# A change to a kernel

A Trainium2 kernel in Tile. Each change is traced through the code before it is run; then its result is given, and at the end why.

## The inputs

From the reference program:

~~~python
D_MODEL = 2048
BATCH = 1
SEQ = 256
DEPTH = 1
D_MIX = D_MODEL
HEAD_DIM = 128
N_Q_HEADS = 8
N_KV_HEADS = 2
GROUP = N_Q_HEADS // N_KV_HEADS
ATTN_W = N_Q_HEADS * HEAD_DIM
LRU_W = D_MIX - ATTN_W
LRU_BLOCKS = 8
LRU_BW = LRU_W // LRU_BLOCKS
LRU_C = 8.0
CONV_W = 4
CONV_LEFT = 2
D_FF = 5632
PLE_DIM = 256
GRID_W = 64
ROPE_THETA = 10000.0
AXIS_DIM = HEAD_DIM // 2
Q_BLOCK = 128
EPS = 1e-6
IN_COLS = ATTN_W + 2 * N_KV_HEADS * HEAD_DIM + 2 * LRU_W
kernel_name = "hymba_style_bidir_attn_rglru_macaron_layer"
_drawn_inputs = setup_inputs
def setup_inputs(seed: int = 0) -> dict:
    key = jax.random.key(seed)
    ks = jax.random.split(key, 32)
    f32 = jnp.float32
    def w(k, shape, fan_in, gain=1.0):
        return jax.random.normal(k, shape, f32) * (gain * fan_in ** -0.5)
    def gain(k, shape):
        return jnp.ones(shape, f32) + 0.01 * jax.random.normal(k, shape, f32)
    a0 = jax.random.uniform(ks[20], (DEPTH, 2, LRU_W), f32, 0.9, 0.999)
    sg = a0 ** (1.0 / LRU_C)
    lam = jnp.log(sg) - jnp.log1p(-sg)
    return {
        "x": jax.random.normal(ks[0], (BATCH, SEQ, D_MODEL), f32),
        "p": jax.random.normal(ks[1], (DEPTH, BATCH, SEQ, PLE_DIM), f32),
        "norm_ffn1": gain(ks[2], (DEPTH, D_MODEL)),
        "w1_ffn1": w(ks[3], (DEPTH, D_MODEL, D_FF), D_MODEL),
        "w3_ffn1": w(ks[4], (DEPTH, D_MODEL, D_FF), D_MODEL),
        "w2_ffn1": w(ks[5], (DEPTH, D_FF, D_MODEL), D_FF),
        "norm_mix": gain(ks[6], (DEPTH, D_MODEL)),
        "w_in": w(ks[7], (DEPTH, D_MODEL, IN_COLS), D_MODEL),
        "q_norm": gain(ks[8], (DEPTH, HEAD_DIM)),
        "k_norm": gain(ks[9], (DEPTH, HEAD_DIM)),
        "conv_w": w(ks[10], (DEPTH, CONV_W, LRU_W), CONV_W),
        "conv_b": 0.01 * jax.random.normal(ks[11], (DEPTH, LRU_W), f32),
        "lru_wa": w(ks[12], (DEPTH, 2, LRU_BLOCKS, LRU_BW, LRU_BW), LRU_BW),
        "lru_ba": 0.01 * jax.random.normal(ks[13], (DEPTH, 2, LRU_BLOCKS, LRU_BW), f32),
        "lru_wi": w(ks[14], (DEPTH, 2, LRU_BLOCKS, LRU_BW, LRU_BW), LRU_BW),
        "lru_bi": 0.01 * jax.random.normal(ks[15], (DEPTH, 2, LRU_BLOCKS, LRU_BW), f32),
        "lru_lambda": lam,
        "w_out": w(ks[16], (DEPTH, D_MIX, D_MODEL), D_MIX),
        "norm_ffn2": gain(ks[17], (DEPTH, D_MODEL)),
        "w1_ffn2": w(ks[18], (DEPTH, D_MODEL, D_FF), D_MODEL),
        "w3_ffn2": w(ks[19], (DEPTH, D_MODEL, D_FF), D_MODEL),
        "w2_ffn2": w(ks[21], (DEPTH, D_FF, D_MODEL), D_FF),
        "norm_ple": gain(ks[22], (DEPTH, D_MODEL)),
        "w_ple_gate": w(ks[23], (DEPTH, D_MODEL, D_MODEL), D_MODEL),
        "w_ple_proj": w(ks[24], (DEPTH, PLE_DIM, D_MODEL), PLE_DIM),
        "norm_final": gain(ks[25], (D_MODEL,)),
    }
def setup_inputs(seed=0):
    import zlib
    import numpy as np
    out = dict(_drawn_inputs(seed))
    spreads = {}
    factors = {'norm_ffn1': 8.0,
     'norm_mix': 8.0,
     'q_norm': 35.146,
     'k_norm': 35.557,
     'lru_ba': 64.0,
     'lru_bi': 49.407,
     'norm_ffn2': 200.0,
     'norm_ple': 200.0,
     'norm_final': 161.505,
     'p': 29.903,
     'conv_b': 8.0,
     'w_ple_gate': 46.456,
     'w_ple_proj': 29.737}
    for name, (base, spread) in spreads.items():
        noise = np.random.default_rng([zlib.crc32(name.encode()), seed]).standard_normal(out[name].shape)
        drawn = base * np.exp(spread * noise) if base else spread * noise
        out[name] = __import__('jax').numpy.asarray(drawn.astype(out[name].dtype))
    for name, factor in factors.items():
        out[name] = (out[name] * factor).astype(out[name].dtype)
    return out
~~~

## The kernel

This version passes the check below.

~~~python
import math
from contextlib import contextmanager
import numpy as np
import concourse.bass as bass
import concourse.tile as tile
from concourse import mybir
from concourse.masks import make_identity
from concourse._compat import with_exitstack
F32 = mybir.dt.float32
F32R = mybir.dt.float32r
AF = mybir.ActivationFunctionType
ALU = mybir.AluOpType
AX = mybir.AxisListType
PSUM = bass.MemoryType.PSUM
P = 128
D = 2048
S = 256
NH = S // P
FF = 5632
C = 512
NKD = D // P
NFC = FF // C
EPS = 1e-6
HD = 128
GRID_W = 64
THETA = 10000.0
O_G1, O_GM, O_G2, O_GP = 0, 16, 32, 48
O_BA, O_BI, O_LAM, O_CW, O_CB = 64, 80, 96, 112, 144
N_PAR = 152
@with_exitstack
def hymba_layer(ctx, tc, xT, x, pT, w1a, w3a, w2a, win, lruw, wout, w1b, w3b, w2b,
                wgate, wple, par, qkg, rope, gfin, out):
    nc = tc.nc
    const = ctx.enter_context(tc.tile_pool(name="const", bufs=1))
    wraw = ctx.enter_context(tc.tile_pool(name="wraw", bufs=3))
    wspl = ctx.enter_context(tc.tile_pool(name="wspl", bufs=4))
    act = ctx.enter_context(tc.tile_pool(name="act", bufs=4))
    mid = ctx.enter_context(tc.tile_pool(name="mid", bufs=19))
    tok = ctx.enter_context(tc.tile_pool(name="tok", bufs=7))
    sml = ctx.enter_context(tc.tile_pool(name="sml", bufs=4))
    acc = ctx.enter_context(tc.tile_pool(name="acc", bufs=5, space=PSUM))
    trp = ctx.enter_context(tc.tile_pool(name="trp", bufs=3, space=PSUM))
    def f32(ap):
        return ap.bitcast(F32)
    def flat(ap):
        return ap.rearrange("p a b -> p (a b)")
    def split(src, hi, lo):
        nc.scalar.copy(hi, src)
        nc.vector.tensor_tensor(lo, src, f32(hi), op=ALU.subtract)
    def split_gain(src, gain, hi, lo):
        nc.scalar.activation(hi, src, AF.Copy, scale=gain)
        nc.vector.scalar_tensor_tensor(lo, src, gain, f32(hi), op0=ALU.mult, op1=ALU.subtract)
    def wtiles(src, nk, step=4):
        step = min(step, nk)
        raw = wraw.tile([P, 4, C], F32, tag="raw", name="raw")
        for j in range(0, nk, step):
            nc.sync.dma_start(raw[:, j:j + step, :], src[:, j * C:(j + step) * C].rearrange(
                "p (k n) -> p k n", n=C))
        got = []
        for j in range(0, nk, 2):
            hi = wspl.tile([P, 2, C], F32R, tag="whi", name="whi")
            lo = wspl.tile([P, 2, C], F32R, tag="wlo", name="wlo")
            for i in range(0, 2, min(step, 2)):
                e = i + min(step, 2)
                split(raw[:, j + i:j + e, :], hi[:, i:e, :], lo[:, i:e, :])
            got += [(hi[:, 0, :], lo[:, 0, :]), (hi[:, 1, :], lo[:, 1, :])]
        return got
    @contextmanager
    def later(n):
        at = tc.cur_priority
        tc.cur_priority = at + n
        yield
        tc.cur_priority = at
    def mm3(ps, ah, al, wh, wl, first, last):
        nc.tensor.matmul(ps, lhsT=ah, rhs=wh, start=first, stop=False)
        nc.tensor.matmul(ps, lhsT=ah, rhs=wl, start=False, stop=False)
        nc.tensor.matmul(ps, lhsT=al, rhs=wh, start=False, stop=last)
    def proj(aT, srcs, nk=4, steps=(4, 4, 4, 4)):
        ps = [acc.tile([P, C], F32, tag="acc", name="acc") for _ in range(NH)]
        n = len(srcs)
        for g in range(n):
            if callable(aT[g]):
                aT[g] = aT[g]()
            hi, lo = aT[g]
            ws = wtiles(srcs[g], nk, steps[g % 4])
            for k in range(nk):
                for h in range(NH):
                    cols = slice(h * P, (h + 1) * P)
                    mm3(ps[h], hi[:, k, cols], lo[:, k, cols], *ws[k],
                        first=(g == 0 and k == 0), last=(g == n - 1 and k == nk - 1))
        return ps
    def act_pair(pool, tag):
        return (pool.tile([P, 4, S], F32R, tag=f"{tag}", name=f"{tag}_hi"),
                pool.tile([P, 4, S], F32R, tag=f"{tag}", name=f"{tag}_lo"))
    def act_pair2(tag):
        return (act.tile([P, 4, S], F32R, tag=f"{tag}_hi", name=f"{tag}_hi"),
                act.tile([P, 4, S], F32R, tag=f"{tag}_lo", name=f"{tag}_lo"))
    par_sb = const.tile([P, N_PAR], F32, name="par_sb")
    def first_act(g):
        def make():
            xr = mid.tile([P, 4, S], F32, tag="mid", name="xr")
            step = 2 if g == 0 else 4
            hi, lo = act_pair2("aT")
            for k in range(0, 4, step):
                nc.sync.dma_start(flat(xr[:, k:k + step, :]), xT[g, :, k * S:(k + step) * S])
                if g == 0 and k == 0:
                    nc.sync.dma_start(par_sb, par)
            for k in range(4):
                split_gain(xr[:, k, :], par_sb[:, O_G1 + 4 * g + k:O_G1 + 4 * g + k + 1],
                           hi[:, k, :], lo[:, k, :])
            return hi, lo
        return make
    a1 = [first_act(g) for g in range(4)]
    x_sb = const.tile([P, NH, D], F32, name="x_sb")
    ident = const.tile([P, P], F32, name="ident")
    make_identity(nc, ident)
    mhalf = const.tile([P, 8], F32, name="mhalf")
    nc.gpsimd.memset(mhalf, -0.5)
    def rsqrt(dst, ssum, n, width):
        v = sml.tile([P, 8], F32, tag="rs_v", name="rs_v")[:, :width]
        nc.vector.tensor_scalar(v, ssum, 1.0 / n, EPS, op0=ALU.mult, op1=ALU.add)
        nc.gpsimd.tensor_tensor(dst, v, mhalf[:, :width], op=ALU.pow)
    def square_sum(dst, src):
        junk = tok.tile([P, C], F32, tag="tok", name="junk")
        nc.scalar.activation(junk, src, AF.Square, accum_out=dst)
    def new_ssq():
        return sml.tile([P, NH, 4], F32, tag="ssq", name="ssq", bufs=2)
    def inv_rms(ssq):
        s = sml.tile([P, NH], F32, tag="ssum", name="ssum", bufs=2)
        nc.vector.reduce_sum(s, ssq, axis=AX.X)
        r = sml.tile([P, NH], F32, tag="inv", name="inv", bufs=2)
        rsqrt(r, s, D, NH)
        return r
    def transpose_into(blocks, evac):
        for b in range(2):
            ps = trp.tile([P, 2, S], F32, tag="tr", name="tr")
            for j in range(2):
                for h in range(NH):
                    nc.tensor.transpose(ps[:, j, h * P:(h + 1) * P],
                                        blocks[h][:, (2 * b + j) * P:(2 * b + j + 1) * P], ident)
            evac(b, ps)
    def residual(ps, n, scale):
        for h in range(NH):
            xs = x_sb[:, h, n * C:(n + 1) * C]
            nc.vector.scalar_tensor_tensor(xs, ps[h], scale, xs, op0=ALU.mult, op1=ALU.add)
    def next_act(n, gain_at, ssq):
        hi, lo = act_pair2("aT")
        def evac(b, ps):
            for j in range(2):
                k = 2 * b + j
                at = gain_at + 4 * n + k
                split_gain(ps[:, j, :], par_sb[:, at:at + 1], hi[:, k, :], lo[:, k, :])
        blocks = [x_sb[:, h, n * C:(n + 1) * C] for h in range(NH)]
        transpose_into(blocks, evac)
        for h in range(NH):
            square_sum(ssq[:, h, n:n + 1], blocks[h])
        return hi, lo
    def ffn(aT, norm, w1, w3, w2, gain_at, steps):
        r = None
        for part, (c0, c1) in enumerate(((0, 6), (6, NFC))):
            hT = []
            for c in range(c0, c1):
                pg = proj(aT, [w1[c, g] for g in range(4)], steps=steps if c == 0 else (4, 4, 4, 4))
                if r is None:
                    r = norm()
                sg = []
                for h in range(NH):
                    s = tok.tile([P, C], F32, tag="tok", name="sg")
                    nc.scalar.activation(s, pg[h], AF.Silu, scale=r[:, h:h + 1])
                    sg.append(s)
                pu = proj(aT, [w3[c, g] for g in range(4)])
                hs = []
                for h in range(NH):
                    t = tok.tile([P, C], F32, tag="tok", name="hs")
                    nc.vector.scalar_tensor_tensor(t, pu[h], r[:, h:h + 1], sg[h],
                                                   op0=ALU.mult, op1=ALU.mult)
                    hs.append(t)
                hi, lo = act_pair(mid, "mid")
                transpose_into(hs, lambda b, ps: split(
                    ps, hi[:, 2 * b:2 * b + 2, :], lo[:, 2 * b:2 * b + 2, :]))
                hT.append((hi, lo))
            done = part == 1
            nxt = []
            ssq = new_ssq() if done else None
            for n in range(4):
                ps = proj(hT, [w2[n, g] for g in range(c0, c1)])
                residual(ps, n, 0.5)
                if done:
                    nxt.append(next_act(n, gain_at, ssq))
        return nxt, inv_rms(ssq)
    def first_norm():
        for h in range(NH):
            nc.sync.dma_start(x_sb[:, h, :], x[h * P:(h + 1) * P, :])
        ssq = new_ssq()
        for h in range(NH):
            for n in range(4):
                square_sum(ssq[:, h, n:n + 1], x_sb[:, h, n * C:(n + 1) * C])
        return inv_rms(ssq)
    am, rm = ffn(a1, first_norm, w1a, w3a, w2a, O_GM, (1, 2, 4, 4))
    early = tc.cur_priority
    tc.cur_priority = early - 2000
    qkg_sb = tok.tile([P, C], F32, tag="tok", name="qkg_sb").rearrange("p (a d) -> p a d", d=HD)
    nc.sync.dma_start(qkg_sb, qkg.rearrange("p (a d) -> p a d", d=HD))
    rope_sb = tok.tile([P, C], F32, tag="tok", name="rope_sb")
    nc.sync.dma_start(rope_sb, rope)
    rope_sb = rope_sb.rearrange("p (a h d) -> p a h d", a=2, d=HD)
    tabs = const.tile([P, 2, 2, NH, HD], F32, name="tabs")
    for m in range(2):
        for t in range(2):
            for h in range(NH):
                nc.vector.tensor_mul(tabs[:, m, t, h, :], rope_sb[:, t, h, :], qkg_sb[:, 2 * m + t, :])
    cneg = const.tile([P, 16], F32, name="cneg")
    lam = par_sb[:, O_LAM:O_LAM + 16]
    t0 = sml.tile([P, 16], F32, tag="l0", name="l0", bufs=1)
    t1 = sml.tile([P, 16], F32, tag="l1", name="l1", bufs=1)
    t2 = sml.tile([P, 16], F32, tag="l2", name="l2", bufs=1)
    neg = sml.tile([P, 16], F32, tag="l3", name="l3", bufs=1)
    nc.vector.tensor_scalar(neg, lam, -1.0, None, op0=ALU.mult)
    nc.vector.tensor_tensor(t0, lam, neg, op=ALU.min)
    nc.scalar.activation(t0, t0, AF.Exp)
    nc.vector.tensor_scalar(t1, t0, 2.0, None, op0=ALU.add)
    nc.vector.reciprocal(t1, t1)
    nc.vector.tensor_mul(t0, t0, t1)
    nc.vector.tensor_mul(t1, t0, t0)
    nc.vector.tensor_scalar(t2, t1, 1.0 / 17, 1.0 / 15, op0=ALU.mult, op1=ALU.add)
    for k in (13, 11, 9, 7, 5, 3, 1):
        nc.vector.tensor_mul(t2, t2, t1)
        nc.vector.tensor_scalar(t2, t2, 1.0 / k, None, op0=ALU.add)
    nc.vector.tensor_mul(t2, t2, t0)
    nc.vector.tensor_scalar(neg, neg, 0.0, None, op0=ALU.max)
    nc.vector.scalar_tensor_tensor(t2, t2, 2.0, neg, op0=ALU.mult, op1=ALU.add)
    nc.vector.tensor_scalar(cneg, t2, -8.0, None, op0=ALU.mult)
    chalf = const.tile([P, 16], F32, name="chalf")
    nc.vector.tensor_scalar(chalf, t2, 4.0, None, op0=ALU.mult)
    tc.cur_priority = early
    def mtile(name):
        return mid.tile([P, 4, S], F32, tag="mid", name=name)
    uc, ucs = [], []
    for g in range(2):
        pu = proj(am, [win[3 + g, k] for k in range(4)])
        us = []
        for h in range(NH):
            t = tok.tile([P, C], F32, tag="tok", name="us")
            nc.scalar.activation(t, pu[h], AF.Copy, scale=rm[:, h:h + 1])
            us.append(t)
        u = mtile("uc")
        def conv(b, ps, u=u, g=g):
            for j in range(2):
                k = 2 * b + j
                blk = 4 * g + k
                def w(tap):
                    at = O_CW + 8 * tap + blk
                    return par_sb[:, at:at + 1]
                o, i = u[:, k, :], ps[:, j, :]
                nc.scalar.activation(o, i, AF.Identity, scale=w(2),
                                     bias=par_sb[:, O_CB + blk:O_CB + blk + 1])
                for tap, so, si in ((0, slice(2, S), slice(0, S - 2)),
                                    (1, slice(1, S), slice(0, S - 1)),
                                    (3, slice(0, S - 1), slice(1, S))):
                    nc.vector.scalar_tensor_tensor(o[:, so], i[:, si], w(tap), o[:, so],
                                                   op0=ALU.mult, op1=ALU.add)
        transpose_into(us, conv)
        hi, lo = act_pair(mid, "mid")
        split(u, hi, lo)
        uc.append(u)
        ucs.append((hi, lo))
    hsum = [None, None]
    def gates(d):
        raw = wraw.tile([P, 4, C], F32, tag="raw", name="raw")
        nc.sync.dma_start(raw, lruw[d].rearrange("p (k n) -> p k n", n=C))
        ws = []
        for m in range(2):
            hi = mid.tile([P, 2, C], F32R, tag="mid", name="gw_hi")
            lo = mid.tile([P, 2, C], F32R, tag="mid", name="gw_lo")
            split(raw[:, 2 * m:2 * m + 2, :], hi, lo)
            ws.append((hi, lo))
        made = []
        for g in range(2):
            hi, lo = ucs[g]
            for m in range(2):
                o = mtile("gate")
                wh, wl = ws[m][0][:, g, :], ws[m][1][:, g, :]
                for b in range(2):
                    ps = trp.tile([P, 2, S], F32, tag="tr", name="tr")
                    for j in range(2):
                        k = 2 * b + j
                        wc = slice(k * P, (k + 1) * P)
                        mm3(ps[:, j, :], wh[:, wc], wl[:, wc], hi[:, k, :], lo[:, k, :], True, True)
                    for j in range(2):
                        k = 2 * b + j
                        at = (O_BA, O_BI)[m] + 8 * d + 4 * g + k
                        nc.scalar.activation(o[:, k, :], ps[:, j, :], AF.Sigmoid,
                                             bias=par_sb[:, at:at + 1])
                made.append(o)
        for g in range(2):
            t, i = made[2 * g:2 * g + 2]
            a = mtile("a")
            for k in range(4):
                at = 8 * d + 4 * g + k
                nc.scalar.activation(a[:, k, :], t[:, k, :], AF.Exp, scale=cneg[:, at:at + 1])
                nc.scalar.activation(t[:, k, :], t[:, k, :], AF.Tanh, scale=chalf[:, at:at + 1])
            made.append(a)
        for g in range(2):
            t, i = made[2 * g:2 * g + 2]
            a = made[4 + g]
            nc.scalar.activation(flat(t), flat(t), AF.Sqrt)
            nc.gpsimd.tensor_tensor(flat(i), flat(i), flat(uc[g]), op=ALU.mult)
            nc.vector.scalar_tensor_tensor(flat(t), flat(a), 1.0, flat(t), op0=ALU.add, op1=ALU.mult)
            nc.vector.tensor_mul(flat(t), flat(t), flat(i))
            for k in range(4):
                rev = slice(None, None, -1) if d else slice(None)
                nc.vector.tensor_tensor_scan(i[:, k, rev], a[:, k, rev], t[:, k, rev], 0.0,
                                             op0=ALU.mult, op1=ALU.add)
            if d:
                nc.gpsimd.tensor_tensor(flat(i), flat(i), flat(hsum[g]), op=ALU.add)
            hsum[g] = i
    with later(100):
        gates(0)
    with later(220):
        gates(1)
    def head_rms(src, nh, half):
        ss = sml.tile([P, 4], F32, tag="qss", name="qss")[:, :nh]
        junk = tok.tile([P, C], F32, tag="tok", name="junk")
        for i in range(nh):
            nc.scalar.activation(junk[:, i * HD:(i + 1) * HD], src[:, i * HD:(i + 1) * HD],
                                 AF.Square, accum_out=ss[:, i:i + 1])
        rs = sml.tile([P, 4], F32, tag="qrs", name="qrs")[:, :nh]
        rsqrt(rs, ss, HD, nh)
        return rs
    def rotate(src, nh, half, m):
        sv = src.rearrange("p (h d) -> p h d", d=HD)
        w = nh * HD
        sq = tok.tile([P, C], F32, tag="tok", name="sq")[:, :w].rearrange("p (h d) -> p h d", d=HD)
        cb = tabs[:, m, 0, half, :].unsqueeze(1).broadcast_to([P, nh, HD])
        sb = tabs[:, m, 1, half, :].unsqueeze(1).broadcast_to([P, nh, HD])
        for e in range(2):
            nc.vector.tensor_tensor(sq[:, :, e::2], sv[:, :, 1 - e::2], sb[:, :, e::2], op=ALU.mult)
        nc.vector.tensor_tensor(sv, sv, cb, op=ALU.mult)
        nc.vector.tensor_tensor(sv, sv, sq, op=ALU.add)
        return src
    kv = []
    pkv = proj(am, [win[2, k] for k in range(4)])
    kro = []
    for h in range(NH):
        t = tok.tile([P, C], F32, tag="kv", name="kv", bufs=2)
        nc.scalar.activation(t, pkv[h], AF.Copy, scale=rm[:, h:h + 1])
        kv.append(t)
        rs = head_rms(t[:, 0:2 * HD], 2, h)
        for j in range(2):
            nc.vector.tensor_scalar(t[:, j * HD:(j + 1) * HD], t[:, j * HD:(j + 1) * HD],
                                    rs[:, j:j + 1], None, op0=ALU.mult)
        kro.append(rotate(t[:, 0:2 * HD], 2, h, 1))
    kT = mtile("kT")[:, 0:2, :]
    ps = trp.tile([P, 2, S], F32, tag="tr", name="tr")
    for j in range(2):
        for h in range(NH):
            nc.tensor.transpose(ps[:, j, h * P:(h + 1) * P], kro[h][:, j * P:(j + 1) * P], ident)
    nc.scalar.copy(kT, ps)
    scale = 1.0 / math.sqrt(HD)
    mixT = []
    for qc in range(2):
        pq = proj(am, [win[qc, k] for k in range(4)])
        qro, qsc = [], []
        for h in range(NH):
            t = tok.tile([P, C], F32, tag="tok", name="qs")
            nc.scalar.activation(t, pq[h], AF.Copy, scale=rm[:, h:h + 1])
            rs = head_rms(t, 4, h)
            qs = sml.tile([P, 4], F32, tag="qsc", name="qsc")
            nc.vector.tensor_scalar(qs, rs, scale, None, op0=ALU.mult)
            qsc.append(qs)
            qro.append(rotate(t, 4, h, 0))
        qT = mtile("qT")
        transpose_into(qro, lambda b, ps: nc.scalar.copy(qT[:, 2 * b:2 * b + 2, :], ps))
        hi, lo = act_pair(mid, "mid")
        for hp in range(2):
            pn = []
            for h in range(NH):
                ps = trp.tile([P, 2, S], F32, tag="tr", name="tr")
                for j in range(2):
                    nc.tensor.matmul(ps[:, j, :], lhsT=qT[:, 2 * hp + j, h * P:(h + 1) * P],
                                     rhs=kT[:, qc, :], start=True, stop=True)
                st = sml.tile([P, 4, 2], F32, tag="st", name="st")
                nc.vector.reduce_max(st[:, 0, :], ps, axis=AX.X)
                hq = qsc[h][:, 2 * hp:2 * hp + 2]
                nc.vector.scalar_tensor_tensor(st[:, 1, :], st[:, 0, :], -1.0, hq,
                                               op0=ALU.mult, op1=ALU.mult)
                pt = tok.tile([P, C], F32, tag="tok", name="pt").rearrange("p (j s) -> p j s", s=S)
                for j in range(2):
                    nc.scalar.activation(pt[:, j, :], ps[:, j, :], AF.Exp, scale=hq[:, j:j + 1],
                                         bias=st[:, 1, j:j + 1], accum_out=st[:, 2, j:j + 1])
                nc.vector.reciprocal(st[:, 3, :], st[:, 2, :])
                for j in range(2):
                    nc.vector.tensor_scalar(pt[:, j, :], pt[:, j, :], st[:, 3, j:j + 1], None,
                                            op0=ALU.mult)
                pn.append(pt)
            po = trp.tile([P, 2, S], F32, tag="tr", name="po")
            for j in range(2):
                ps = trp.tile([P, 2, S], F32, tag="tr", name="tr")
                for sb in range(2):
                    for h in range(NH):
                        nc.tensor.transpose(ps[:, sb, h * P:(h + 1) * P],
                                            pn[h][:, j, sb * P:(sb + 1) * P], ident)
                pT_sb = tok.tile([P, C], F32, tag="tok", name="pT_sb").rearrange("p (j s) -> p j s", s=S)
                nc.scalar.copy(pT_sb, ps)
                for sb in range(2):
                    nc.tensor.matmul(po[:, j, :], lhsT=kv[sb][:, (2 + qc) * HD:(3 + qc) * HD],
                                     rhs=pT_sb[:, sb, :], start=sb == 0, stop=sb == 1)
            split(po, hi[:, 2 * hp:2 * hp + 2, :], lo[:, 2 * hp:2 * hp + 2, :])
        mixT.append((hi, lo))
    for g in range(2):
        py = proj(am, [win[5 + g, k] for k in range(4)])
        ys = []
        for h in range(NH):
            t = tok.tile([P, C], F32, tag="tok", name="ys")
            nc.scalar.activation(t, py[h], AF.Gelu_apprx_tanh, scale=rm[:, h:h + 1])
            ys.append(t)
        hi, lo = act_pair(mid, "mid")
        hs = hsum[g]
        def times(b, ps, hs=hs, hi=hi, lo=lo):
            part = hs[:, 2 * b:2 * b + 2, :]
            nc.vector.tensor_tensor(part, ps, part, op=ALU.mult)
            split(part, hi[:, 2 * b:2 * b + 2, :], lo[:, 2 * b:2 * b + 2, :])
        transpose_into(ys, times)
        mixT.append((hi, lo))
    a2, ssq2 = [], new_ssq()
    for n in range(4):
        ps = proj(mixT, [wout[n, g] for g in range(4)])
        residual(ps, n, 1.0)
        a2.append(next_act(n, O_G2, ssq2))
    r2 = inv_rms(ssq2)
    ap, rp = ffn(a2, lambda: r2, w1b, w3b, w2b, O_GP, (4, 4, 4, 4))
    pr = wraw.tile([P, 4, C], F32, tag="raw", name="raw")
    nc.sync.dma_start(pr[:, 0, :], pT)
    pp = mid.tile([P, 4, S], F32R, tag="mid", name="pp")
    split(pr[:, 0, :].rearrange("p (k t) -> p k t", t=S), pp[:, 0:2, :], pp[:, 2:4, :])
    gf = []
    for n in range(2):
        t = mtile("gf")
        nc.sync.dma_start(flat(t), gfin[n * 1024:(n + 1) * 1024].partition_broadcast(P))
        gf += [flat(t[:, 0:2, :]), flat(t[:, 2:4, :])]
    ssq3 = new_ssq()
    def embed(n):
        pe = []
        for ps in proj([(pp[:, 0:2, :], pp[:, 2:4, :])], [wple[n]], nk=2):
            t = tok.tile([P, C], F32, tag="tok", name="pe")
            nc.scalar.copy(t, ps)
            pe.append(t)
        return pe
    def gated(n, h, ps, pe):
        xs = x_sb[:, h, n * C:(n + 1) * C]
        s = tok.tile([P, C], F32, tag="tok", name="gs")
        nc.scalar.activation(s, ps, AF.Sigmoid, scale=rp[:, h:h + 1])
        nc.vector.tensor_mul(s, s, pe)
        nc.vector.tensor_add(xs, xs, s)
        square_sum(ssq3[:, h, n:n + 1], xs)
        return xs
    for n in range(3):
        pe = embed(n)
        pg = proj(ap, [wgate[n, g] for g in range(4)])
        for h in range(NH):
            xs = gated(n, h, pg[h], pe[h])
            nc.vector.tensor_mul(xs, xs, gf[n])
    pe = embed(3)
    held = []
    for g in range(4):
        raw = wraw.tile([P, 4, C], F32, tag="raw", name="raw")
        nc.sync.dma_start(raw, wgate[3, g].rearrange("p (k n) -> p k n", n=C))
        for j in range(0, 4, 2):
            hi = mid.tile([P, 2, C], F32R, tag="mid", name="wh_hi")
            lo = mid.tile([P, 2, C], F32R, tag="mid", name="wh_lo")
            split(raw[:, j:j + 2, :], hi, lo)
            held += [(hi[:, 0, :], lo[:, 0, :]), (hi[:, 1, :], lo[:, 1, :])]
    for h in range(NH):
        ps = acc.tile([P, C], F32, tag="acc", name="acc")
        for k in range(NKD):
            hi, lo = ap[k // 4]
            cols = slice(h * P, (h + 1) * P)
            mm3(ps, hi[:, k % 4, cols], lo[:, k % 4, cols], *held[k], first=k == 0, last=k == NKD - 1)
        xs = gated(3, h, ps, pe[h])
        ss = sml.tile([P, 1], F32, tag="fss", name="fss")
        nc.vector.reduce_sum(ss, ssq3[:, h, :], axis=AX.X)
        rf = sml.tile([P, 1], F32, tag="frs", name="frs")
        rsqrt(rf, ss, D, 1)
        for n in (3, 0, 1, 2):
            xs = x_sb[:, h, n * C:(n + 1) * C]
            if n == 3:
                nc.vector.scalar_tensor_tensor(xs, xs, rf, gf[3], op0=ALU.mult, op1=ALU.mult)
            elif n == 2:
                nc.vector.tensor_scalar(xs, xs, rf, None, op0=ALU.mult)
            else:
                nc.scalar.activation(xs, xs, AF.Copy, scale=rf)
            nc.sync.dma_start(out[h * P:(h + 1) * P, n * C:(n + 1) * C], xs)
def _tiles(w, kg=4):
    k, n = w.shape
    t = w.reshape(k // (kg * P), kg, P, n // C, C).transpose(3, 0, 2, 1, 4)
    return np.ascontiguousarray(t).reshape(n // C, k // (kg * P), P, kg * C)
def _cols(v):
    return np.ascontiguousarray(v.reshape(-1, P).T)
def _rope_tables():
    f = np.float32
    rows = S // GRID_W
    r = np.repeat(np.arange(rows, dtype=f), GRID_W)
    c = np.tile(np.arange(GRID_W, dtype=f), rows)
    ax = HD // 2
    inv = np.power(f(THETA), -np.arange(0, ax, 2, dtype=f) / f(ax)).astype(f)
    ang = np.concatenate([r[:, None] * inv, c[:, None] * inv], axis=-1).astype(f)
    cos, sin = np.cos(ang), np.sin(ang)
    cf = np.repeat(cos, 2, axis=-1)
    sf = np.stack([-sin, sin], axis=-1).reshape(S, HD)
    both = np.stack([cf, sf]).reshape(2, NH, P, HD).transpose(2, 0, 1, 3)
    return np.ascontiguousarray(both.reshape(P, 2 * NH * HD).astype(f))
def kernel(x, p, norm_ffn1, w1_ffn1, w3_ffn1, w2_ffn1, norm_mix, w_in, q_norm, k_norm,
           conv_w, conv_b, lru_wa, lru_ba, lru_wi, lru_bi, lru_lambda, w_out,
           norm_ffn2, w1_ffn2, w3_ffn2, w2_ffn2, norm_ple, w_ple_gate, w_ple_proj, norm_final):
    import concourse.bacc as bacc
    from concourse.bass_utils import run_bass_kernel_spmd
    A = np.asarray
    x0 = A(x)[0]
    lru = np.stack([A(lru_wa)[0], A(lru_wi)[0]]).reshape(2, 2, 2, 4, P, P)
    lru = np.ascontiguousarray(lru.transpose(1, 4, 0, 2, 3, 5)).reshape(2, P, 4 * C)
    par = np.concatenate([_cols(A(v)[0]) for v in (norm_ffn1, norm_mix, norm_ffn2, norm_ple, lru_ba,
                                                   lru_bi, lru_lambda, conv_w, conv_b)], axis=1)
    def swapped(v):
        return v.reshape(-1, 2)[:, ::-1].reshape(-1)
    qn, kn = A(q_norm)[0], A(k_norm)[0]
    qkg = np.concatenate([qn, swapped(qn), kn, swapped(kn)])
    arrays = {
        "xT": np.ascontiguousarray(x0.T.reshape(4, 4, P, S).transpose(0, 2, 1, 3)).reshape(4, P, 4 * S),
        "x": x0,
        "pT": np.ascontiguousarray(A(p)[0, 0].T.reshape(2, P, S).transpose(1, 0, 2)).reshape(P, 2 * S),
        "w1a": _tiles(A(w1_ffn1)[0]), "w3a": _tiles(A(w3_ffn1)[0]), "w2a": _tiles(A(w2_ffn1)[0]),
        "win": _tiles(A(w_in)[0]),
        "lruw": lru,
        "wout": _tiles(A(w_out)[0]),
        "w1b": _tiles(A(w1_ffn2)[0]), "w3b": _tiles(A(w3_ffn2)[0]), "w2b": _tiles(A(w2_ffn2)[0]),
        "wgate": _tiles(A(w_ple_gate)[0]),
        "wple": _tiles(A(w_ple_proj)[0], 2)[:, 0],
        "par": par,
        "qkg": np.broadcast_to(qkg, (P, 4 * HD)),
        "rope": _rope_tables(),
        "gfin": A(norm_final),
    }
    nc = bacc.Bacc("TRN2", target_bir_lowering=False, num_devices=1)
    sent, args = {}, []
    for name, a in arrays.items():
        a = np.ascontiguousarray(a)
        sent[f"in_{name}"] = a
        args.append(nc.dram_tensor(f"in_{name}", a.shape, mybir.dt.from_np(a.dtype), kind="ExternalInput").ap())
    args.append(nc.dram_tensor("out_0", (S, D), F32, kind="ExternalOutput").ap())
    with tile.TileContext(nc, schedule_with_timeline_sim=True) as tc:
        hymba_layer(tc, *args)
    r = run_bass_kernel_spmd(nc, [sent], core_ids=[0])
    return r.results[0]["out_0"].reshape(1, S, D)
~~~

## The check

Each version is built for the chip and then run in the instruction-level simulator with its race detector on. The run must end, and the outputs must be finite and agree with the reference within bounds. A version can fail by a data race, a semaphore race, a deadlock, NaN or inf, wrong values, a read of memory that it has not written, or a refusal by the build. The simulator fills memory that was never written with NaN and refuses most reads of bytes that still belong to an earlier tile. Tile gives a tile its slot at its first write; tiles of one tag take their slots in the order in which the code first writes them, while other ready work may be reordered; a deadlock over slots is found when the kernel is built.

## Change 1, to the kernel above

~~~diff
--- before.py
+++ after.py
@@ -27,6 +27,7 @@
 O_G1, O_GM, O_G2, O_GP = 0, 16, 32, 48
 O_BA, O_BI, O_LAM, O_CW, O_CB = 64, 80, 96, 112, 144
 N_PAR = 152
+LATER = 60
 @with_exitstack
 def hymba_layer(ctx, tc, xT, x, pT, w1a, w3a, w2a, win, lruw, wout, w1b, w3b, w2b,
                 wgate, wple, par, qkg, rope, gfin, out):
@@ -50,11 +51,12 @@
     def split_gain(src, gain, hi, lo):
         nc.scalar.activation(hi, src, AF.Copy, scale=gain)
         nc.vector.scalar_tensor_tensor(lo, src, gain, f32(hi), op0=ALU.mult, op1=ALU.subtract)
+    newest = [None]
     def wtiles(src, nk, step=4):
         step = min(step, nk)
         raw = wraw.tile([P, 4, C], F32, tag="raw", name="raw")
         for j in range(0, nk, step):
-            nc.sync.dma_start(raw[:, j:j + step, :], src[:, j * C:(j + step) * C].rearrange(
+            newest[0] = nc.sync.dma_start(raw[:, j:j + step, :], src[:, j * C:(j + step) * C].rearrange(
                 "p (k n) -> p k n", n=C))
         got = []
         for j in range(0, nk, 2):
@@ -230,21 +232,12 @@
     nc.vector.tensor_scalar(neg, neg, 0.0, None, op0=ALU.max)
     nc.vector.scalar_tensor_tensor(t2, t2, 2.0, neg, op0=ALU.mult, op1=ALU.add)
     nc.vector.tensor_scalar(cneg, t2, -8.0, None, op0=ALU.mult)
-    chalf = const.tile([P, 16], F32, name="chalf")
-    nc.vector.tensor_scalar(chalf, t2, 4.0, None, op0=ALU.mult)
     tc.cur_priority = early
     def mtile(name):
         return mid.tile([P, 4, S], F32, tag="mid", name=name)
-    uc, ucs = [], []
-    for g in range(2):
-        pu = proj(am, [win[3 + g, k] for k in range(4)])
-        us = []
-        for h in range(NH):
-            t = tok.tile([P, C], F32, tag="tok", name="us")
-            nc.scalar.activation(t, pu[h], AF.Copy, scale=rm[:, h:h + 1])
-            us.append(t)
+    def conv(us):
         u = mtile("uc")
-        def conv(b, ps, u=u, g=g):
+        def taps(b, ps):
             for j in range(2):
                 k = 2 * b + j
                 blk = 4 * g + k
@@ -259,65 +252,69 @@
                                     (3, slice(0, S - 1), slice(1, S))):
                     nc.vector.scalar_tensor_tensor(o[:, so], i[:, si], w(tap), o[:, so],
                                                    op0=ALU.mult, op1=ALU.add)
-        transpose_into(us, conv)
+        transpose_into(us, taps)
         hi, lo = act_pair(mid, "mid")
         split(u, hi, lo)
-        uc.append(u)
-        ucs.append((hi, lo))
-    hsum = [None, None]
-    def gates(d):
+        return u, hi, lo
+    def scans(g, u, hi, lo):
         raw = wraw.tile([P, 4, C], F32, tag="raw", name="raw")
-        nc.sync.dma_start(raw, lruw[d].rearrange("p (k n) -> p k n", n=C))
-        ws = []
-        for m in range(2):
-            hi = mid.tile([P, 2, C], F32R, tag="mid", name="gw_hi")
-            lo = mid.tile([P, 2, C], F32R, tag="mid", name="gw_lo")
-            split(raw[:, 2 * m:2 * m + 2, :], hi, lo)
-            ws.append((hi, lo))
-        made = []
-        for g in range(2):
-            hi, lo = ucs[g]
+        load = nc.sync.dma_start(raw, lruw[g].rearrange("p (k n) -> p k n", n=C))
+        tc.add_manual_dep(load.ins, newest[0].ins.name, mybir.DependencyInfo(
+            mybir.DependencyClass.NoSync, mybir.DependencyReason.DATA), reason="loads in order")
+        r, i = [], []
+        for d in range(2):
+            wh = mid.tile([P, 2, C], F32R, tag="mid", name="gw_hi")
+            wl = mid.tile([P, 2, C], F32R, tag="mid", name="gw_lo")
+            split(raw[:, 2 * d:2 * d + 2, :], wh, wl)
             for m in range(2):
                 o = mtile("gate")
-                wh, wl = ws[m][0][:, g, :], ws[m][1][:, g, :]
                 for b in range(2):
                     ps = trp.tile([P, 2, S], F32, tag="tr", name="tr")
                     for j in range(2):
                         k = 2 * b + j
                         wc = slice(k * P, (k + 1) * P)
-                        mm3(ps[:, j, :], wh[:, wc], wl[:, wc], hi[:, k, :], lo[:, k, :], True, True)
+                        mm3(ps[:, j, :], wh[:, m, wc], wl[:, m, wc], hi[:, k, :], lo[:, k, :],
+                            True, True)
                     for j in range(2):
                         k = 2 * b + j
                         at = (O_BA, O_BI)[m] + 8 * d + 4 * g + k
                         nc.scalar.activation(o[:, k, :], ps[:, j, :], AF.Sigmoid,
                                              bias=par_sb[:, at:at + 1])
-                made.append(o)
-        for g in range(2):
-            t, i = made[2 * g:2 * g + 2]
-            a = mtile("a")
-            for k in range(4):
-                at = 8 * d + 4 * g + k
-                nc.scalar.activation(a[:, k, :], t[:, k, :], AF.Exp, scale=cneg[:, at:at + 1])
-                nc.scalar.activation(t[:, k, :], t[:, k, :], AF.Tanh, scale=chalf[:, at:at + 1])
-            made.append(a)
-        for g in range(2):
-            t, i = made[2 * g:2 * g + 2]
-            a = made[4 + g]
-            nc.scalar.activation(flat(t), flat(t), AF.Sqrt)
-            nc.gpsimd.tensor_tensor(flat(i), flat(i), flat(uc[g]), op=ALU.mult)
-            nc.vector.scalar_tensor_tensor(flat(t), flat(a), 1.0, flat(t), op0=ALU.add, op1=ALU.mult)
-            nc.vector.tensor_mul(flat(t), flat(t), flat(i))
+                (r, i)[m].append(o)
+        a = []
+        for d in range(2):
+            t = mtile("a")
+            cb = cneg[:, 8 * d + 4 * g:8 * d + 4 * g + 4].unsqueeze(2).broadcast_to([P, 4, S])
+            nc.gpsimd.tensor_tensor(r[d], r[d], cb, op=ALU.mult)
+            nc.scalar.activation(flat(t), flat(r[d]), AF.Exp)
+            nc.scalar.activation(flat(r[d]), flat(r[d]), AF.Tanh, scale=-0.5)
+            a.append(t)
+        for d in range(2):
+            nc.scalar.activation(flat(r[d]), flat(r[d]), AF.Sqrt)
+            nc.gpsimd.tensor_tensor(flat(i[d]), flat(i[d]), flat(u), op=ALU.mult)
+            nc.vector.scalar_tensor_tensor(flat(r[d]), flat(a[d]), 1.0, flat(r[d]),
+                                           op0=ALU.add, op1=ALU.mult)
+            nc.vector.tensor_mul(flat(r[d]), flat(r[d]), flat(i[d]))
             for k in range(4):
                 rev = slice(None, None, -1) if d else slice(None)
-                nc.vector.tensor_tensor_scan(i[:, k, rev], a[:, k, rev], t[:, k, rev], 0.0,
+                nc.vector.tensor_tensor_scan(i[d][:, k, rev], a[d][:, k, rev], r[d][:, k, rev], 0.0,
                                              op0=ALU.mult, op1=ALU.add)
-            if d:
-                nc.gpsimd.tensor_tensor(flat(i), flat(i), flat(hsum[g]), op=ALU.add)
-            hsum[g] = i
-    with later(100):
-        gates(0)
-    with later(220):
-        gates(1)
+        nc.gpsimd.tensor_tensor(flat(i[0]), flat(i[0]), flat(i[1]), op=ALU.add)
+        return i[0]
+    def token_major(ps, func):
+        got = []
+        for h in range(NH):
+            t = tok.tile([P, C], F32, tag="tok", name="us")
+            nc.scalar.activation(t, ps[h], func, scale=rm[:, h:h + 1])
+            got.append(t)
+        return got
+    ucs, hsum = [], []
+    for g in range(2):
+        us = token_major(proj(am, [win[3 + g, k] for k in range(4)]), AF.Copy)
+        if g:
+            with later(LATER):
+                hsum.append(scans(0, *ucs[0]))
+        ucs.append(conv(us))
     def head_rms(src, nh, half):
         ss = sml.tile([P, 4], F32, tag="qss", name="qss")[:, :nh]
         junk = tok.tile([P, C], F32, tag="tok", name="junk")
@@ -356,6 +353,8 @@
         for h in range(NH):
             nc.tensor.transpose(ps[:, j, h * P:(h + 1) * P], kro[h][:, j * P:(j + 1) * P], ident)
     nc.scalar.copy(kT, ps)
+    with later(LATER):
+        hsum.append(scans(1, *ucs[1]))
     scale = 1.0 / math.sqrt(HD)
     mixT = []
     for qc in range(2):
@@ -408,12 +407,7 @@
             split(po, hi[:, 2 * hp:2 * hp + 2, :], lo[:, 2 * hp:2 * hp + 2, :])
         mixT.append((hi, lo))
     for g in range(2):
-        py = proj(am, [win[5 + g, k] for k in range(4)])
-        ys = []
-        for h in range(NH):
-            t = tok.tile([P, C], F32, tag="tok", name="ys")
-            nc.scalar.activation(t, py[h], AF.Gelu_apprx_tanh, scale=rm[:, h:h + 1])
-            ys.append(t)
+        ys = token_major(proj(am, [win[5 + g, k] for k in range(4)]), AF.Gelu_apprx_tanh)
         hi, lo = act_pair(mid, "mid")
         hs = hsum[g]
         def times(b, ps, hs=hs, hi=hi, lo=lo):
@@ -517,7 +511,7 @@
     A = np.asarray
     x0 = A(x)[0]
     lru = np.stack([A(lru_wa)[0], A(lru_wi)[0]]).reshape(2, 2, 2, 4, P, P)
-    lru = np.ascontiguousarray(lru.transpose(1, 4, 0, 2, 3, 5)).reshape(2, P, 4 * C)
+    lru = np.ascontiguousarray(lru.transpose(2, 4, 1, 0, 3, 5)).reshape(2, P, 4 * C)
     par = np.concatenate([_cols(A(v)[0]) for v in (norm_ffn1, norm_mix, norm_ffn2, norm_ple, lru_ba,
                                                    lru_bi, lru_lambda, conv_w, conv_b)], axis=1)
     def swapped(v):
~~~

### Trace

1. The hunks, in order.
 - New constant `LATER = 60`.
 - `newest = [None]`; `wtiles` keeps its last `dma_start` (tag `raw`, 3 slots).
 - `chalf` goes (const pool, 64 bytes a partition).
 - `conv(us)` replaces the inline convolution (tags `mid`, `tr`), with an inner `taps` reading `g`.
 - `gates(d)` becomes `scans(g, u, hi, lo)`: one `raw` load from `lruw[g]`, a manual edge, weights in `mid`, gates in `tr` and `mid`, exponent by a GpSimd multiply with broadcast `cneg`.
 - `token_major` makes the `us`/`ys` tiles (tag `tok`).
 - `scans(0)` is traced before the second `conv`, `scans(1)` after `kT`.
 - The host transpose of `lru` changes.

2. Host layout. `np.stack(...).reshape(2, 2, 2, 4, P, P)` has axes m, d, g, k, in, out. `transpose(2, 4, 1, 0, 3, 5)` gives g, in, d, m, k, out, then `(2, P, 4*C)`. In `scans`, `raw` is `[P, 4, C]` and its middle index is 2d+m. `split(raw[:, 2 * d:2 * d + 2, :], wh, wl)` leaves index m in `wh`, and `wh[:, m, wc]` with wc = k*128.. selects block k. Trip g=0,d=0,m=0,k=0: wa, direction 0, block 0. Trip g=0,d=1,m=0,k=2: raw row 2, columns 256..383, which is wa, direction 1, block 2. Trip g=1,d=1,m=1,k=3: `lruw[1]`, raw row 3, columns 384..511, which is wi, direction 1, block 7. The bias for that trip is O_BI+8+4+3 = 95, the last `lru_bi` column. Indices agree.

3. Which list gets which gate? `(r, i)[m].append(o)` sends m=0 (wa, O_BA) to `r` and m=1 (wi, O_BI) to `i`; each gains its entry in d order, so `r[d]` and `i[d]` hold direction d.

4. Does `taps` see the right `g`? It has no default argument any more. `conv` has no local `g`, so it reads the layer function's `g`, bound by `for g in range(2)`. `transpose_into(us, taps)` calls it at once: 0 at the first call, 1 at the second. `scans` and `proj` bind their own `g`. Blocks 0..3, then 4..7.

5. Algebra. `cneg` = -8·sp. Before: a = exp(cneg·r) and tanh(4·sp·r). Now r[d] becomes L = cneg·r, a = exp(L), and tanh(-0.5·L) = tanh(4·sp·r), positive because L is negative. The square root therefore gets the same positive argument up to rounding, and (1+a)·sqrt((1-a)/(1+a)) = sqrt(1-a²). `cneg[:, 8*d+4*g : 8*d+4*g+4]` takes the four columns once indexed 8d+4g+k, and `unsqueeze(2).broadcast_to([P, 4, S])` repeats each over S=256, matching the tile's k axis. Removing `chalf` leaves no reader: its only uses were in `gates`.

6. In-place order within one d. GpSimd rewrites `r[d]`, ScalarE reads it into `t` by Exp, then overwrites it by Tanh. If Tanh came first, Exp would be wrong; both touch the same tile and the tracked read-then-write keeps code order. The scan reads `a[d]` and `r[d]` and writes `i[d]`; the gate in `i[d]` was already consumed by `tensor_mul`. The last add takes `i[0]` forward and `i[1]` reversed, the same sum as before.

7. Operand legality. The new GpSimd multiply has all operands in SBUF (`r[d]`, `cneg`), fp32, partitions from dim 0 and a zero step only in the free dimension. The Trainium skill's GPSIMD page gives each core its own 16 partitions for elementwise work, so the following partition-aligned operations move nothing across cores; dependencies to ScalarE and VectorE are tracked. The matmul operands remain float32r [128,128] and [128,256].

8. PSUM. Each `tr` tile is one bank, 2×256×4 = 2048 bytes. The j=0 group ends before j=1 starts with `start`; the Trainium skill's PSUM page says this clears bits over the bank, not data, so the finished j=0 sums survive. Banks: 5 + 3 = 8, as before.

9. Slots of `mid`, 19, in writing order. First conv: u, hi, lo = 3. `scans(0)`: four weight halves, four gates, two `a` tiles = 10, total 13. Second conv adds 3: 16 even with nothing released. At `scans(1)`: hsum[0], second u/hi/lo, kT, then 10 = 15. Attention adds qT and a pair, while scan temporaries can finish without anything later. Near the end: mixT 8 tiles plus hsum 2 = 10. The ten tiles left from the FFN are freed by its w2 projections, which need no new `mid` tile. Every serial peak is under 19.

10. Can postponement by 60 close a ring? Within each tag first writes follow code order, so, where each tag's serial peak fits its slots, the earliest unexecuted instruction waits only on earlier ones. The two `us` tiles of g=1 stay live over `scans(0)`, but `scans` takes no `tok`, `acc` or `wspl` tile. The second convolution's `tr` and `mid` tiles queue behind `scans(0)`, which needs ucs[0] and takes only `raw`, `tr` and `mid` tiles. The kv weights' `raw` tiles queue behind the `lruw` load, which waits for one of three `raw` slots, freed by splits of earlier loads. No ring appears.

11. Manual edge. Is its direction dangerous? `tc.add_manual_dep(load.ins, newest[0].ins.name, ...)` puts the later load as source and the earlier load as target. Tile's `issue_after` describes an edge to the named instruction from those issued behind it, so `load` follows `newest[0]`. At `scans(0)` that is the last load of `win[4, 3]`; at `scans(1)`, of `win[2, 3]`; both are set and both sit on the sync queue. The reverse direction would contradict the `raw` order and deadlock, but the form says otherwise. NoSync carries no data here: the loads fill different tiles and slot reuse has its own tracked waits.

12. Lifetimes and names. `ucs[0]` is appended in trip 0 before `scans(0, *ucs[0])`; `ucs[1]` exists before `scans(1, ...)`. `hsum` has two entries in order before `hs = hsum[g]`. `mtile` is defined ahead of both helpers, and every slice of gates and `a` is written before being read. `token_major` keeps `rm[:, h:h+1]` and the function argument.

13. Weighing. Layout, algebra, slots and order all close. The riskiest new item is the manual edge, closed by `load.ins` as the dependent end; next is the broadcast multiply, closed by the column slice 8d+4g. The forecast is that this version runs to the end with values close to those before.

Verdict before the run: it passes the check (chance of passing: 88 in 100).

### Result

The version passed the check.

## Why change 1 passed

A near version deadlocked:

~~~text
DeadlockException: Deadlock detected!
  line 544, in kernel: with tile.TileContext(nc, schedule_with_timeline_sim=True) as tc:
~~~

From that version to this one:

~~~diff
--- before.py
+++ after.py
@@ -260,5 +260,5 @@
         raw = wraw.tile([P, 4, C], F32, tag="raw", name="raw")
         load = nc.sync.dma_start(raw, lruw[g].rearrange("p (k n) -> p k n", n=C))
-        tc.add_manual_dep(newest[0].ins, load.ins.name, mybir.DependencyInfo(
+        tc.add_manual_dep(load.ins, newest[0].ins.name, mybir.DependencyInfo(
             mybir.DependencyClass.NoSync, mybir.DependencyReason.DATA), reason="loads in order")
         r, i = [], []
~~~

The easiest place to break is the manual edge in `scans`. `newest[0]` is the last weight load traced before the `lruw` load: the one for `win[4, 3]` at `scans(0)`, and for `win[2, 3]` at `scans(1)`. Both loads write tiles of tag `raw`, and tiles of one tag are first written in code order, so `lruw` must come second.

The printed call `tc.add_manual_dep(load.ins, newest[0].ins.name, ...)` makes `load` the dependent end, so edge and tag order agree. The near version swapped the two ends. The weight load then had to follow the `lruw` load, while the `lruw` tile had to be written after the weight load's tile. That is a ring of two, independent of how many of the three slots are free.

The build stopped with `Deadlock detected!` at the `TileContext` line. The message names no pair of instructions, so the pair is the likely one, but that one call is all that differs. The tag rule comes from the stated check. The meaning of the two arguments follows from the pair of results and fits the description that `issue_after` adds an edge to `ins` from the instructions behind it.

The remaining risks close in code: the `lru` transpose matches `2 * d` and `m`, and `cneg` times -0.5 gives the old `chalf` factor.

On a chip. No chip run of this version is shown, and a pass in the simulator leaves that open.

The trace in hindsight. The forecast was right. Step 11 decided it: it took `load.ins` as the dependent end and said the reverse "would contradict the `raw` order and deadlock", which the near version's run shows.

Recounted: bias column 80+8+4+3 = 95; `mid` 3+10+3 = 16 and 1+3+1+10 = 15; `tr` tile 2·256·4 = 2048 bytes; banks 5+3 = 8.

Step 11 inferred the argument order from another call's description, not from a line that defines it; the two results settle that doubt. Step 10 argued without the edge, leaving it to step 11. The pass also settles the build's slot question raised in steps 9 and 10 for this schedule.

To carry over. When a manual dependency joins two loads into tiles of one pool tag, check that its first argument is the instruction traced later and its second names the earlier one. Where the earlier load is its tile's first write, the reverse closes a ring with the tag's first-write order, even where the edge is NoSync and slots are free.
